# Step 3: two buffers for the head output, a later normalisation of the previous head, and a re-packed scratch layout

A Trainium2 kernel in raw Bass, reviewed for correctness before it was run.

## The reference

~~~python
import jax, jax.numpy as jnp
from jax import lax
import numpy as np
D_MODEL = 1024
BATCH = 1
SEQ = 1024
DEPTH = 1
D_MIX = D_MODEL
D_HGRN = D_MIX // 2
D_CONV = D_MIX - D_HGRN
HGRN_HEAD_DIM = 128
HGRN_HEADS = D_HGRN // HGRN_HEAD_DIM
CHUNK = 64
CONV_WIDTH = 31
CONV_PAD = CONV_WIDTH // 2
N_IN = 5 * D_HGRN + 2 * D_CONV
PEER_HEADS = 8
PEER_KEYS = 128
PEER_EXPERTS = PEER_KEYS * PEER_KEYS
PEER_TOPK = 16
PEER_DKEY = 256
PEER_HALF = PEER_DKEY // 2
PEER_BLOCK = 128
EPS = 1e-6
kernel_name = 'hgrn2_conformer_peer_hybrid_encoder'
def _rmsnorm(x, g):
    xf = x.astype(jnp.float32)
    y = xf * lax.rsqrt(jnp.mean(xf * xf, axis=-1, keepdims=True) + EPS)
    return (y * g.astype(jnp.float32)).astype(x.dtype)
def _modulate(h, shift, scale):
    return h * (1 + scale[:, None, :]) + shift[:, None, :]
def _chunk_recurrence(q, k, v, logf):
    nb, nh, L, dk = q.shape
    dv = v.shape[-1]
    nc = L // CHUNK
    q = q.reshape(nb, nh, nc, CHUNK, dk)
    k = k.reshape(nb, nh, nc, CHUNK, dk)
    logf = logf.reshape(nb, nh, nc, CHUNK, dk)
    v = v.reshape(nb, nh, nc, CHUNK, dv)
    b = jnp.cumsum(logf, axis=3)
    b_ref = b[:, :, :, CHUNK // 2 - 1:CHUNK // 2, :]
    b_last = b[:, :, :, -1:, :]
    qr = q * jnp.exp(b - b_ref)
    kr = k * jnp.exp(b_ref - b)
    scores = jnp.einsum('bhntd,bhnsd->bhnts', qr, kr)
    incl = jnp.tril(jnp.ones((CHUNK, CHUNK), dtype=bool))
    scores = jnp.where(incl, scores, 0.0)
    o_intra = jnp.einsum('bhnts,bhnsv->bhntv', scores, v)
    u = jnp.einsum('bhnsd,bhnsv->bhndv', k * jnp.exp(b_last - b), v)
    a = jnp.exp(b_last[:, :, :, 0, :])
    def step(S, inp):
        a_n, u_n = inp
        return a_n[..., None] * S + u_n, S
    S0 = jnp.zeros((nb, nh, dk, dv), jnp.float32)
    _, S_prev = lax.scan(step, S0, (jnp.moveaxis(a, 2, 0), jnp.moveaxis(u, 2, 0)))
    S_prev = jnp.moveaxis(S_prev, 0, 2)
    o_inter = jnp.einsum('bhntd,bhndv->bhntv', q * jnp.exp(b), S_prev)
    return (o_intra + o_inter).reshape(nb, nh, L, dv)
def _hgrn2(q_raw, ff_raw, fb_raw, i_raw, g_raw, lb_fwd, lb_bwd, norm_g):
    nb, L, _ = q_raw.shape
    f32 = jnp.float32
    def heads(t):
        return t.astype(f32).reshape(nb, L, HGRN_HEADS, HGRN_HEAD_DIM).transpose(0, 2, 1, 3)
    q = jax.nn.silu(heads(q_raw))
    v = heads(i_raw)
    def gates(f_raw, lb):
        z = heads(f_raw)
        lbh = lb.astype(f32).reshape(1, HGRN_HEADS, 1, HGRN_HEAD_DIM)
        logf = jnp.log(lbh + (1 - lbh) * jax.nn.sigmoid(z))
        k = (1 - lbh) * jax.nn.sigmoid(-z)
        return k, logf
    k_f, logf_f = gates(ff_raw, lb_fwd)
    k_b, logf_b = gates(fb_raw, lb_bwd)
    o_f = _chunk_recurrence(q, k_f, v, logf_f)
    flip = lambda t: jnp.flip(t, axis=2)
    o_b = flip(_chunk_recurrence(flip(q), flip(k_b), flip(v), flip(logf_b)))
    o = (o_f + o_b).transpose(0, 2, 1, 3)
    o = o * lax.rsqrt(jnp.mean(o * o, axis=-1, keepdims=True) + EPS)
    o = o * norm_g.astype(f32).reshape(HGRN_HEADS, HGRN_HEAD_DIM)
    o = o.reshape(nb, L, D_HGRN) * jax.nn.silu(g_raw.astype(f32))
    return o.astype(q_raw.dtype)
def _conv_module(a, gate, w, bias, ln_g, ln_b):
    h = a * jax.nn.sigmoid(gate)
    h = lax.conv_general_dilated(
        h, w[:, None, :].astype(h.dtype), window_strides=(1,),
        padding=[(CONV_PAD, CONV_PAD)], dimension_numbers=('NWC', 'WIO', 'NWC'),
        feature_group_count=D_CONV) + bias
    hf = h.astype(jnp.float32)
    mu = jnp.mean(hf, axis=-1, keepdims=True)
    var = jnp.mean(jnp.square(hf - mu), axis=-1, keepdims=True)
    hf = (hf - mu) * lax.rsqrt(var + EPS) * ln_g.astype(jnp.float32) + ln_b.astype(jnp.float32)
    return jax.nn.silu(hf).astype(a.dtype)
def _peer(h, wq, keys1, keys2, u_tab, v_tab):
    nb, L, D = h.shape
    q = (h @ wq).reshape(nb, L, PEER_HEADS, PEER_DKEY)
    q1, q2 = q[..., :PEER_HALF], q[..., PEER_HALF:]
    s1 = jnp.einsum('blhd,kd->blhk', q1, keys1).astype(jnp.float32)
    s2 = jnp.einsum('blhd,kd->blhk', q2, keys2).astype(jnp.float32)
    v1, i1 = lax.top_k(s1, PEER_TOPK)
    v2, i2 = lax.top_k(s2, PEER_TOPK)
    cand = (v1[..., :, None] + v2[..., None, :]).reshape(nb, L, PEER_HEADS, PEER_TOPK * PEER_TOPK)
    sc, ci = lax.top_k(cand, PEER_TOPK)
    e = (jnp.take_along_axis(i1, ci // PEER_TOPK, axis=-1) * PEER_KEYS
         + jnp.take_along_axis(i2, ci % PEER_TOPK, axis=-1))
    w = jax.nn.softmax(sc, axis=-1)
    T = nb * L
    nsel = PEER_HEADS * PEER_TOPK
    hb = h.reshape(T // PEER_BLOCK, PEER_BLOCK, D)
    eb = e.reshape(T // PEER_BLOCK, PEER_BLOCK, nsel)
    wb = w.reshape(T // PEER_BLOCK, PEER_BLOCK, nsel)
    def block(args):
        hx, ex, wx = args
        u_sel = u_tab[ex]
        act = jax.nn.gelu(jnp.einsum('td,tjd->tj', hx, u_sel).astype(jnp.float32), approximate=False)
        coef = (wx * act).astype(hx.dtype)
        return jnp.einsum('tj,tjd->td', coef, v_tab[ex])
    y = lax.map(block, (hb, eb, wb))
    return y.reshape(nb, L, D)
def setup_inputs(seed: int = 0) -> dict:
    key = jax.random.key(seed)
    ks = jax.random.split(key, 24)
    nrm = jax.random.normal
    f32 = jnp.float32
    Dm = D_MODEL
    return {
        'x': nrm(ks[0], (BATCH, SEQ, Dm), f32),
        'c': nrm(ks[1], (BATCH, Dm), f32),
        'ada_w': nrm(ks[2], (DEPTH, Dm, 6 * Dm), f32) * (0.5 * Dm ** -0.5),
        'ada_b': nrm(ks[3], (DEPTH, 6 * Dm), f32) * 0.02,
        'norm_mix_g': 1.0 + 0.05 * nrm(ks[4], (DEPTH, Dm), f32),
        'w_in': nrm(ks[5], (DEPTH, Dm, N_IN), f32) * Dm ** -0.5,
        'lb_gamma_fwd': 0.1 * nrm(ks[6], (DEPTH + 1, D_HGRN), f32),
        'lb_gamma_bwd': 0.1 * nrm(ks[7], (DEPTH + 1, D_HGRN), f32),
        'hgrn_norm_g': 1.0 + 0.05 * nrm(ks[8], (DEPTH, D_HGRN), f32),
        'conv_w': nrm(ks[9], (DEPTH, CONV_WIDTH, D_CONV), f32) * CONV_WIDTH ** -0.5,
        'conv_b': 0.02 * nrm(ks[10], (DEPTH, D_CONV), f32),
        'conv_ln_g': 1.0 + 0.05 * nrm(ks[11], (DEPTH, D_CONV), f32),
        'conv_ln_b': 0.02 * nrm(ks[12], (DEPTH, D_CONV), f32),
        'w_out': nrm(ks[13], (DEPTH, D_MIX, Dm), f32) * D_MIX ** -0.5,
        'norm_ffn_g': 1.0 + 0.05 * nrm(ks[14], (DEPTH, Dm), f32),
        'peer_wq': nrm(ks[15], (DEPTH, Dm, PEER_HEADS * PEER_DKEY), f32) * Dm ** -0.5,
        'peer_keys1': nrm(ks[16], (DEPTH, PEER_KEYS, PEER_HALF), f32) * PEER_HALF ** -0.5,
        'peer_keys2': nrm(ks[17], (DEPTH, PEER_KEYS, PEER_HALF), f32) * PEER_HALF ** -0.5,
        'peer_u': nrm(ks[18], (DEPTH, PEER_EXPERTS, Dm), f32) * Dm ** -0.5,
        'peer_v': nrm(ks[19], (DEPTH, PEER_EXPERTS, Dm), f32),
        'final_ada_w': nrm(ks[20], (Dm, 2 * Dm), f32) * (0.5 * Dm ** -0.5),
        'final_ada_b': 0.02 * nrm(ks[21], (2 * Dm,), f32),
        'final_norm_g': 1.0 + 0.05 * nrm(ks[22], (Dm,), f32),
    }
def reference(x, c, ada_w, ada_b, norm_mix_g, w_in, lb_gamma_fwd, lb_gamma_bwd, hgrn_norm_g,
              conv_w, conv_b, conv_ln_g, conv_ln_b, w_out, norm_ffn_g, peer_wq, peer_keys1,
              peer_keys2, peer_u, peer_v, final_ada_w, final_ada_b, final_norm_g):
    c_act = jax.nn.silu(c)
    lb_fwd_all = jnp.cumsum(jax.nn.softmax(lb_gamma_fwd.astype(jnp.float32), axis=0), axis=0)
    lb_bwd_all = jnp.cumsum(jax.nn.softmax(lb_gamma_bwd.astype(jnp.float32), axis=0), axis=0)
    splits = [D_HGRN, 2 * D_HGRN, 3 * D_HGRN, 4 * D_HGRN, 5 * D_HGRN, 5 * D_HGRN + D_CONV]
    h = x
    for l in range(DEPTH):
        mod = c_act @ ada_w[l] + ada_b[l]
        sh1, sc1, g1, sh2, sc2, g2 = jnp.split(mod, 6, axis=-1)
        hn = _modulate(_rmsnorm(h, norm_mix_g[l]), sh1, sc1)
        proj = hn @ w_in[l]
        q_r, ff_r, fb_r, i_r, g_r, c_a, c_g = jnp.split(proj, splits, axis=-1)
        o_h = _hgrn2(q_r, ff_r, fb_r, i_r, g_r, lb_fwd_all[l], lb_bwd_all[l], hgrn_norm_g[l])
        o_c = _conv_module(c_a, c_g, conv_w[l], conv_b[l], conv_ln_g[l], conv_ln_b[l])
        mix = jnp.concatenate([o_h, o_c], axis=-1) @ w_out[l]
        h = h + g1[:, None, :] * mix
        hn2 = _modulate(_rmsnorm(h, norm_ffn_g[l]), sh2, sc2)
        ffn = _peer(hn2, peer_wq[l], peer_keys1[l], peer_keys2[l], peer_u[l], peer_v[l])
        h = h + g2[:, None, :] * ffn
    fsh, fsc = jnp.split(c_act @ final_ada_w + final_ada_b, 2, axis=-1)
    return _modulate(_rmsnorm(h, final_norm_g), fsh, fsc)
_drawn_inputs = setup_inputs
def setup_inputs(seed=0):
    import zlib
    import numpy as np
    out = dict(_drawn_inputs(seed))
    spreads = {}
    factors = {'norm_mix_g': 2.798,
     'lb_gamma_fwd': 8.0,
     'lb_gamma_bwd': 8.0,
     'hgrn_norm_g': 3.813,
     'conv_b': 16.163,
     'conv_ln_g': 11.946,
     'conv_ln_b': 29.683,
     'norm_ffn_g': 3.073}
    for name, (base, spread) in spreads.items():
        noise = np.random.default_rng([zlib.crc32(name.encode()), seed]).standard_normal(out[name].shape)
        drawn = base * np.exp(spread * noise) if base else spread * noise
        out[name] = __import__('jax').numpy.asarray(drawn.astype(out[name].dtype))
    for name, factor in factors.items():
        out[name] = (out[name] * factor).astype(out[name].dtype)
    return out
~~~

## The kernel before

This version passed the check below.

Parts that the change does not touch are left out, as marked.

~~~python
from contextlib import ExitStack
import numpy as np
import concourse.bass as bass
from concourse import mybir
F32 = mybir.dt.float32
BF16 = mybir.dt.bfloat16
F32R = mybir.dt.float32r
U32 = mybir.dt.uint32
I32 = mybir.dt.int32
ALU = mybir.AluOpType
ACT = mybir.ActivationFunctionType
AX = mybir.AxisListType
P = 128
T = 1024
D = 1024
DC = D // P
HALF = 512
HEADS = 4
CHUNK = 64
NCH = T // CHUNK
CONV_W = 31
PAD = CONV_W // 2
CONV_C = 4
DCONV = CONV_C * P
PROJ_HEAD = 5
HEAD_TILES = ([(x, 0) for x in ("ff", "fb", "q", "v")]
# ... lines 27 to 29 left out
MADE = 4
PH = 8
KEYS = 128
TOPK = 16
NB = T // P
WT = 32
EPS = 1e-6
LOWEST = -3.0e38
COL = {}
# ... lines 39 to 44 left out
NCOL = _at
KB = 1024
BASE = 16512
# ... lines 48 to 50 left out
CB = 7 * KB
class Mem:
    pass
def two(ap):
    return ap.rearrange("p (h t) -> p h t", h=2)
def rev(ap, back):
    return ap[:, ::-1] if back else ap
def constants(nc, m, io, sem):
    dma = sem("cols_in")
    with nc.Block() as block:
        @block.sync
        def _(sp):
            sp.dma_start(m.cols[:, :], io["cols"]).then_inc(dma, 16)
            sp.dma_start(m.keysT[:, :, :], io["keysT"]).then_inc(dma, 16)
            sp.wait_ge(dma, 32)
# ... lines 66 to 86 left out
def step1(nc, m, io, sem):
# ... lines 88 to 97 left out
    with ctx:
        m.hold = ExitStack()
        ps = m.ps = [m.hold.enter_context(nc.psum_tensor(f"s1_ps{v}", [P, T], F32)) for v in range(2)]
        ps_mod = ctx.enter_context(nc.psum_tensor("s1_mod", [P, 2 * DC], F32))
        ps_ss = ctx.enter_context(nc.psum_tensor("s1_ss", [P, T], F32))
# ... lines 103 to 122 left out
        def _(act):
            act.activation(m.cact[:, :], col("c"), ACT.Silu).then_inc(cact_done, 1)
            for k in range(DC):
                act.wait_ge(x_in[k], 16)
                if k >= 2:
                    act.wait_ge(sq_used, k - 1)
                act.activation(sq[:, k % 2, :], x[:, k, :], ACT.Square).then_inc(sq_ready, 1)
            act.wait_ge(lbx, 1)
            act.activation(lbt[:, 4:8, :], lbt[:, 0:4, :], ACT.Exp).then_inc(lbe, 1)
            act.wait_ge(inv_ready, 1)
            act.activation(r[:, :], r[:, :], ACT.Sqrt).then_inc(r_ready, 1)
            for v in range(2):
                act.wait_ge(row_ready, v + 1)
                act.activation(rows[0:1, v, :], ps[v][0:1, :], ACT.Copy).then_inc(row_taken, 1)
            for n in range(2):
                act.wait_ge(w_in[n], 16)
                act.activation(m.w_hi[n][:, :, :].rearrange("p k m -> p (k m)"), raw[:, n, :], ACT.Copy)\
                    .then_inc(w_rounded, 1)
            for k in range(DC):
                act.wait_ge(y_ready, k + 1)
                act.activation(m.hn_hi[:, :, k, :], two(x[:, k, :]), ACT.Copy).then_inc(hi_ready, 1)
        @block.gpsimd
        def _(pool):
# ... lines 146 to 182 left out
        def _(dve):
# ... lines 184 to 223 left out
            for k in range(DC - 2, DC):
                remainder(k)
def raw_weights(m, name, raw_at):
    return [m.at(f"{name}_raw{s}", [P, DC, P], F32, raw_at + s * 4 * KB) for s in range(2)]
class Weights:
# ... lines 229 to 241 left out
    def round(self, act, pair, s):
        act.wait_ge(self.arrived[s], pair * 16 + 16)
        act.wait_ge(self.used, pair * 2 + s + 1)
        act.activation(self.hi[s][:, :, :], self.raw[s][:, :, :], ACT.Copy).then_inc(self.rounded, 1)
    def remainder(self, pool, pair, s):
        pool.wait_ge(self.rounded, pair * 2 + s + 1)
# ... lines 248 to 267 left out
def step2(nc, m, io, sem):
    at, col = m.at, m.col
    A_SLOTS, A_PER = 5, 12
# ... lines 271 to 282 left out
    with ctx:
        w = Weights(m, sem, "s2w", raw_weights(m, "s2w", f + 30 * KB))
        ps = m.ps
        ps_mu = ctx.enter_context(nc.psum_tensor("s2_mu", [P, T], F32))
        ps_var = ctx.enter_context(nc.psum_tensor("s2_var", [P, T], F32))
# ... lines 288 to 315 left out
        def _(act):
# ... lines 317 to 331 left out
            def take_row(v):
                act.wait_ge(row_ready, v + 1)
                act.activation(vec[0:1, v, :], (ps_mu, ps_var)[v % 2][0:1, :], ACT.Copy).then_inc(row_taken, 1)
            act.sem_inc(sig_ready, 1)
            for c in range(CONV_C):
# ... lines 337 to 346 left out
            for c in range(CONV_C):
                act.wait_ge(d_ready, c + 1)
                if c >= 2:
                    act.wait_ge(sq_used, c - 1)
                act.activation(sq[c % 2][:, :], acc[:, c, :], ACT.Square).then_inc(sq_ready, 1)
            act.wait_ge(var_ready, 1)
            act.activation(r[:, :], ps_var[:, :], ACT.Sqrt, scale=1.0 / DCONV, bias=m.eps[:, 0:1]).then_inc(r_ready, 1)
            for c in range(CONV_C):
# ... lines 355 to 358 left out
                act.drain()
                act.dma_start(m.mix[HEADS + c], acc[:, c, :]).then_inc(stored, 16)
            w.round(act, CONV_C + 2, 1)
            take(3)
            act.wait_ge(stored, 16 * CONV_C)
        @block.gpsimd
        def _(pool):
# ... lines 366 to 369 left out
        def _(pe):
# ... lines 371 to 385 left out
            for c in range(CONV_C):
                if c:
                    w.ready(pe, c, 0)
                    pe.wait_ge(sig_ready, c + 1)
                    project(pe, ps[0], w.hi[0], w.lo[0], m.hn_hi, m.hn_lo).then_inc(w.used, 1)
                    w.ready(pe, c, 1)
                    pe.wait_ge(glu_done, c + 1)
                    project(pe, ps[1], w.hi[1], w.lo[1], m.hn_hi, m.hn_lo).then_inc(w.used, 1)
                ada_rows(range(c * A_PER, (c + 1) * A_PER))
            def head_tile(n):
# ... lines 396 to 400 left out
                else:
                    pe.wait_ge(evac, n - 1)
                project(pe, ps[n % 2], w.hi[n % 2], w.lo[n % 2], m.hn_hi, m.hn_lo).then_inc(w.used, 1)
            def means(cs):
                for c in cs:
# ... lines 406 to 420 left out
            for c in range(CONV_C):
                pe.wait_ge(sq_ready, c + 1)
                for h in range(2):
                    mm = pe.matmul(ps_var[:, h * HALF:(h + 1) * HALF], m.ones[:, :],
                                   sq[c % 2][:, h * HALF:(h + 1) * HALF], start=(c == 0), stop=(c == CONV_C - 1))
                mm.then_inc(sq_used, 1)
            pe.drain().then_inc(var_ready, 1)
# ... lines 428 to 432 left out
        def _(dve):
            dve.sem_inc(glu_done, 1)
            dve.memset(hp[:, 0:PAD], 0.0)
            dve.memset(hp[:, PAD + T:T + 2 * PAD], 0.0)
            cw = m.cols[:, COL["conv_w"][0]:COL["conv_w"][1]].rearrange("p (c k) -> p c k", c=CONV_C)
            bias = m.cols[:, COL["conv_b"][0]:COL["conv_b"][1]]
            for c in range(CONV_C):
                dve.wait_ge(sig_ready, c + 2)
# ... lines 441 to 450 left out
            for c in range(CONV_C):
                dve.scalar_tensor_tensor(acc[:, c, :], ps_mu[:, :], -1.0 / DCONV, acc[:, c, :], ALU.mult, ALU.add)\
                   .then_inc(d_ready, 1)
            dve.wait_ge(r_ready, 1)
            dve.reciprocal(r[:, :], r[:, :])
            dve.drain()
            for c in range(CONV_C):
                dve.tensor_tensor(acc[:, c, :], acc[:, c, :], r[:, :], ALU.mult).then_inc(xr, 1)
            dve.wait_ge(mod_ready, 1)
            dve.tensor_tensor(m.mods[:, 2:8, :], ps[0][:, 0:6 * DC].rearrange("p (v k) -> p v k", v=6),
                              col("mod_b")[:, 2 * DC:].rearrange("p (v k) -> p v k", v=6), ALU.add)
            dve.drain()
            for v, g in ((4, "g_ffn"), (7, "g_fin")):
                dve.scalar_tensor_tensor(m.mods[:, v, :], m.mods[:, v, :], 1.0, col(g), ALU.add, ALU.mult)
def step3(nc, m, io, sem):
    at = m.at
    W = 4 * KB
    f = [F0 + n * W for n in range(18)]
    low, kk, q, vT = m.head.low, m.head.kk, m.head.q, m.head.vT
    vtok = at("s3_vtok", [P, NB, P], F32, f[7])
    qe = [at(f"s3_qe{d}", [P, T], F32, f[8 + 4 * d]) for d in range(2)]
    ku = [at(f"s3_ku{d}", [P, T], F32, f[9 + 4 * d]) for d in range(2)]
    qr = [at(f"s3_qr{d}", [P, T], F32, f[10 + 4 * d]) for d in range(2)]
    kr = [at(f"s3_kr{d}", [P, T], F32, f[11 + 4 * d]) for d in range(2)]
    reset, o = at("s3_reset", [P, T], F32, f[16]), at("s3_o", [P, T], F32, f[17])
    e = R0 + 80 * KB
    state = [at(f"s3_state{d}", [P, NCH, P], F32, e + 8 * KB * d) for d in range(2)]
    st = [at(f"s3_st{d}", [P, NB, P], F32, e + 16 * KB + W * d) for d in range(2)]
    kt = [at(f"s3_kt{d}", [P, NB, P], F32, e + 24 * KB + W * d) for d in range(2)]
    sq = at("s3_sq", [P, T], F32, e + 24 * KB)
    r = at("s3_r", [P, T], F32, e + 41 * KB)
    dec = at("s3_dec", [P, 2, NCH], F32, e + 32 * KB)
    g = at("s3_g", [P, T], F32, f[6])
    ctx = ExitStack()
    with ctx:
        m.hold.close()
        w = Weights(m, sem, "s3w", raw_weights(m, "s3w", e + 33 * KB))
        m.hold = ExitStack()
        ps = m.ps = [m.hold.enter_context(nc.psum_tensor(f"s3_ps{s}", [P, T], F32)) for s in range(2)]
        po = ctx.enter_context(nc.psum_tensor("s3_po", [P, T], F32))
        pm = [ctx.enter_context(nc.psum_tensor(f"s3_pm{s}", [P, HALF], F32)) for s in range(2)]
        const, evac = sem("s3_const"), sem("s3_evac")
        k_ready = [sem(f"s3_k_r{d}") for d in range(2)]
        log_ready = [sem(f"s3_log{d}") for d in range(2)]
        prep = [sem(f"s3_prep{d}") for d in range(2)]
        powers = [sem(f"s3_pow{d}") for d in range(2)]
        ku_power = [sem(f"s3_kup{d}") for d in range(2)]
        ku_ready = [sem(f"s3_ku_r{d}") for d in range(2)]
        factors = [sem(f"s3_fac{d}") for d in range(2)]
        q_ready, v_ready, g_ready = sem("s3_q_r"), sem("s3_v_r"), sem("s3_g_r")
        v_turned, vtok_ready = sem("s3_vturn"), sem("s3_vtok_r")
        pm_ready = [sem(f"s3_pm_r{s}") for s in range(2)]
        pm_used = [sem(f"s3_pm_u{s}") for s in range(2)]
        o_ready, o_copied, sq_ready = sem("s3_o_r"), sem("s3_o_c"), sem("s3_sq_r")
        mix_hi, lo_pool, lo_dve, mixed = sem("s3_mix_hi"), sem("s3_lo_pool"), sem("s3_lo_dve"), sem("s3_mixed")
        mix_in = [sem(f"s3_mix_in{i}") for i in range(2 * HEADS - 1)]
        next_in = sem("s3_next_in")
        inv, root, done, stored = sem("s3_inv"), sem("s3_root"), sem("s3_done"), sem("s3_stored")
        block = ctx.enter_context(nc.Block())
        W0, NT = 2 * CONV_C + MADE, len(HEAD_TILES) - MADE
        def allowed(quad, d):
# ... lines 512 to 514 left out
        def place(part, d, odd, i):
            first = odd if d == 0 else 1 - odd
            n = 4 * part + 2 * i + first
            return n, (NCH - 1 - n if d else n)
        FROM_DRAM = [HEADS + c for c in range(CONV_C)] + list(range(HEADS - 1))
        raw = [at(f"s3_mix{i}", [P, T], F32, f[n]) for i, n in enumerate((0, 1, 2, 3, 4, 5, 9))]
# ... lines 521 to 525 left out
        def _(sp):
# ... lines 527 to 533 left out
            for i, k in enumerate(FROM_DRAM):
                if k < HEADS:
                    sp.wait_ge(stored, 16 * (k + 1))
                sp.dma_start(raw[i][:, :], m.mix[k]).then_inc(mix_in[i], 16)
            sp.wait_ge(o_ready, HEADS)
            for i in range(2):
# ... lines 540 to 543 left out
        def _(pool):
            pool.memset(reset[:, :], 1.0)
            pool.drain()
            pool.memset(reset[:, 0::CHUNK], 0.0)
            for d in range(2):
                pool.memset(st[d][:, :, :], 0.0)
# ... lines 550 to 554 left out
            for i, k in enumerate(FROM_DRAM):
                if i % 2 == 0:
                    pool.wait_ge(mix_hi, i + 1)
                    pool.tensor_tensor(m.hn_lo[:, :, k, :], two(raw[i][:, :]), m.hn_hi[:, :, k, :].bitcast(F32),
                                       ALU.subtract).then_inc(lo_pool, 1)
        @block.tensor
        def _(pe):
            def project_part(kind, h, ks):
                n = tile_of(kind, h)
                if 0 in ks:
                    w.ready(pe, n // 2, n % 2)
                    if n >= 2:
                        pe.wait_ge(evac, n - 1)
                mm = project(pe, ps[n % 2], w.hi[n % 2], w.lo[n % 2], m.hn_hi, m.hn_lo, ks)
                if DC - 1 in ks:
                    mm.then_inc(w.used, 1)
# ... lines 571 to 573 left out
            def recurrence(h):
# ... lines 575 to 587 left out
                for b in range(NB):
                    mm = pe.transpose(po[:, b * P:(b + 1) * P], vT[:, b * P:(b + 1) * P], m.ident[:, :])
                mm.then_inc(v_turned, 1)
                for d in range(2):
# ... lines 592 to 620 left out
                for b in range(NB):
                    c = slice(b * P, (b + 1) * P)
                    pe.matmul(po[:, c], vtok[:, b, :], st[0][:, b, :], start=True, stop=False)
                    pe.matmul(po[:, c], vtok[:, b, :], st[1][:, b, :], start=False, stop=False)
                    for n in (2 * b, 2 * b + 1):
                        t = slice(n * CHUNK, (n + 1) * CHUNK)
                        pe.matmul(po[:, t], state[0][:, n, :], qe[0][:, t], start=False, stop=False)
                        mm = pe.matmul(po[:, t], state[1][:, NCH - 1 - n, :], qe[1][:, t], start=False, stop=(n % 2 == 1))
                mm.then_inc(o_ready, 1)
            def sums(h):
                pe.wait_ge(sq_ready, h + 1)
                for b in range(2):
                    pe.matmul(pm[b][:, :], m.ones[:, :], sq[:, b * HALF:(b + 1) * HALF],
                              start=True, stop=True).then_inc(pm_ready[b], 1)
            w.begin(pe)
# ... lines 636 to 646 left out
            def mix_part(k):
                for n in range(2):
                    mm = project(pe, ps[n], w.hi[n], w.lo[n], m.hn_hi, m.hn_lo, (k,), first=FROM_DRAM[0], last=HEADS - 1)
                return mm
            for n in range(2):
# ... lines 652 to 666 left out
        def _(act):
# ... lines 668 to 689 left out
            def value(h):
                n = tile_of("v", h)
                act.wait_ge(w.used, n + 3)
                if h:
                    act.wait_ge(v_turned, h)
                act.activation(vT[:, :], ps[n % 2][:, :], ACT.Copy)
                act.drain().then_inc(v_ready, 1)
                act.sem_inc(evac, 1)
                round_tile(n + 2)
            def gate(h):
                n = tile_of("g", h)
                act.wait_ge(w.used, n + 3)
                if h:
                    act.wait_ge(done, h)
                act.activation(g[:, :], ps[n % 2][:, :], ACT.Silu)
                act.drain().then_inc(g_ready, 1)
                act.sem_inc(evac, 1)
                round_tile(n + 2)
            def power(h, d):
                act.wait_ge(prep[d], h + 1)
                last = CHUNK - 1 if d == 0 else 0
                act.activation(ku[d][:, :], ku[d][:, :], ACT.Exp).then_inc(ku_power[d], 1)
                act.activation(kr[d][:, :], qr[d][:, :], ACT.Exp, scale=-1.0)
                act.activation(dec[:, d, :], qe[d][:, last::CHUNK], ACT.Exp)
                act.drain()
                act.activation(qr[d][:, :], qr[d][:, :], ACT.Exp)
                act.activation(qe[d][:, :], qe[d][:, :], ACT.Exp)
                act.drain().then_inc(powers[d], 1)
            def root_of(h):
                act.wait_ge(inv, h + 1)
                act.activation(r[:, :], r[:, :], ACT.Sqrt)
                act.drain().then_inc(root, 1)
            def last_root():
                for b in range(2):
                    act.wait_ge(pm_ready[b], 9 * HEADS)
                    act.activation(r[:, b * HALF:(b + 1) * HALF], pm[b][:, :], ACT.Sqrt, scale=1.0 / P,
                                   bias=m.eps[:, 0:1])
                act.drain().then_inc(root, 1)
            def square_of(h):
                act.wait_ge(o_copied, h + 1)
                act.activation(sq[:, :], o[:, :], ACT.Square)
                act.drain().then_inc(sq_ready, 1)
            def logs(h):
                for d in range(2):
                    act.activation(low[d][:, :], low[d][:, :], ACT.Ln, scale=m.omlb[:, d, h:h + 1],
                                   bias=m.lb[:, d, h:h + 1])
                    act.drain().then_inc(log_ready[d], 1)
            for made in (*k_ready, q_ready, v_ready):
                act.sem_inc(made, 1)
            logs(0)
            power(0, 0)
            power(0, 1)
            for h in range(HEADS):
                nxt = h + 1 < HEADS
                if nxt:
                    forget(h + 1, 0)
                    forget(h + 1, 1)
                    query(h + 1)
                act.wait_ge(v_turned, h + 1)
                act.activation(vtok[:, :, :], po[:, :].rearrange("p (b v) -> p b v", b=NB), ACT.Copy)
                act.drain().then_inc(vtok_ready, 1)
                if h:
                    root_of(h - 1)
                for d in range(2):
                    for half in range(2):
                        act.wait_ge(pm_ready[half], 9 * h + d + 1)
                        act.activation(kt[d][:, 4 * half:4 * half + 4, :],
                                       pm[half][:, :].rearrange("p (b v) -> p b v", b=4), ACT.Copy)
                        act.drain().then_inc(pm_used[half], 1)
                if h:
                    act.wait_ge(done, h)
                    act.dma_start(m.mix[h - 1], o[:, :]).then_inc(stored, 16)
                if nxt:
                    if h + 2 < HEADS:
                        value(h + 1)
                    logs(h + 1)
                gate(h)
                if not nxt:
                    act.wait_ge(w.used, NT + 2)
                    for i, k in enumerate(FROM_DRAM):
                        act.wait_ge(mix_in[i], 16)
                        act.activation(m.hn_hi[:, :, k, :], two(raw[i][:, :]), ACT.Copy).then_inc(mix_hi, 1)
                square_of(h)
                if nxt:
                    power(h + 1, 0)
                    if h + 2 == HEADS:
                        value(h + 1)
                if nxt:
                    power(h + 1, 1)
            last_root()
            act.wait_ge(done, HEADS)
            act.activation(m.hn_hi[:, :, HEADS - 1, :], two(o[:, :]), ACT.Copy).then_inc(mix_hi, 1)
            act.wait_ge(stored, 16 * (HEADS - 1))
        @block.vector
        def _(dve):
            chunks = lambda ap: ap.rearrange("p (n c) -> p n c", c=CHUNK)
            def prepare(h):
                for d in range(2):
                    mid, last = (CHUNK // 2 - 1, CHUNK - 1) if d == 0 else (CHUNK // 2, 0)
                    dve.wait_ge(k_ready[d], h + 1)
                    dve.tensor_scalar(kk[d][:, :], kk[d][:, :], m.omlb[:, d, h:h + 1], None, ALU.mult)
                    if h:
                        dve.wait_ge(o_ready, h)
                    elif d == 0:
                        dve.wait_ge(const, 1)
                    dve.wait_ge(log_ready[d], h + 1)
                    dve.tensor_tensor_scan(rev(qe[d][:, :], d), reset[:, :], rev(low[d][:, :], d), 0.0,
                                           ALU.mult, ALU.add)
                    dve.drain()
                    b = chunks(qe[d][:, :])
                    spread = lambda i: b[:, :, i:i + 1].broadcast_to([P, NCH, CHUNK])
                    dve.tensor_tensor(chunks(qr[d][:, :]), b, spread(mid), ALU.subtract)
                    dve.tensor_tensor(chunks(ku[d][:, :]), spread(last), b, ALU.subtract)
                    dve.drain().then_inc(prep[d], 1)
            def finish(h):
                if h + 1 < HEADS:
                    dve.reciprocal(r[:, :], r[:, :])
                    dve.drain().then_inc(inv, 1)
                    dve.wait_ge(root, h + 1)
                else:
                    dve.wait_ge(root, h + 1)
                    dve.reciprocal(r[:, :], r[:, :])
                    dve.drain()
                dve.wait_ge(g_ready, h + 1)
                dve.tensor_tensor(o[:, :], o[:, :], r[:, :], ALU.mult)
                dve.drain()
                gain = COL["g_hgrn"][0] + h
                dve.scalar_tensor_tensor(o[:, :], o[:, :], m.cols[:, gain:gain + 1], g[:, :], ALU.mult, ALU.mult)
                dve.drain().then_inc(done, 1)
            prepare(0)
            for h in range(HEADS):
                dve.wait_ge(q_ready, h + 1)
                for d in range(2):
                    dve.wait_ge(ku_power[d], h + 1)
                    dve.tensor_tensor(ku[d][:, :], ku[d][:, :], kk[d][:, :], ALU.mult).then_inc(ku_ready[d], 1)
                    dve.wait_ge(powers[d], h + 1)
                    dve.tensor_tensor(kr[d][:, :], kr[d][:, :], kk[d][:, :], ALU.mult)
                    dve.tensor_tensor(qr[d][:, :], qr[d][:, :], q[:, :], ALU.mult)
                    dve.tensor_tensor(qe[d][:, :], qe[d][:, :], q[:, :], ALU.mult)
                    dve.drain().then_inc(factors[d], 1)
                if h:
                    finish(h - 1)
                for d in range(2):
                    for half in range(2):
                        dve.wait_ge(pm_ready[half], 9 * h + 3 + d)
                        for quad in range(4):
                            rows, t0, t1 = allowed(quad, d)
                            mask = m.mask[rows, d:d + 1, t0:t1].broadcast_to([32, 4, t1 - t0])
                            dve.copy_predicated(st[d][rows, 4 * half:4 * half + 4, t0:t1], mask,
                                                pm[half][rows, :].rearrange("p (b t) -> p b t", b=4)[:, :, t0:t1])
                        dve.drain().then_inc(pm_used[half], 1)
                for part in range(4):
                    for odd in range(2):
                        dve.wait_ge(pm_ready[odd], 9 * h + 5 + part)
                    for j in range(4):
                        for d in range(2):
                            n = 4 * part + j
                            c = NCH - 1 - n if d else n
                            if n < NCH - 1:
                                slot = 2 * d + j // 2
                                dve.scalar_tensor_tensor(state[d][:, n + 1, :], state[d][:, n, :], dec[:, d, c:c + 1],
                                                         pm[c % 2][:, slot * P:(slot + 1) * P], ALU.mult, ALU.add)
                        dve.drain()
                    for odd in range(2):
                        dve.drain().then_inc(pm_used[odd], 1)
                if h + 1 == HEADS:
                    for i, k in enumerate(FROM_DRAM):
                        if i % 2:
                            dve.wait_ge(mix_hi, i + 1)
                            dve.tensor_tensor(m.hn_lo[:, :, k, :], two(raw[i][:, :]), m.hn_hi[:, :, k, :].bitcast(F32),
                                              ALU.subtract).then_inc(lo_dve, 1)
                dve.wait_ge(o_ready, h + 1)
                if h:
                    dve.wait_ge(stored, 16 * h)
                dve.tensor_copy(o[:, :], po[:, :])
                dve.drain().then_inc(o_copied, 1)
                if h + 1 < HEADS:
                    prepare(h + 1)
                    for b in range(2):
                        dve.wait_ge(pm_ready[b], 9 * h + 9)
                        dve.tensor_scalar(r[:, b * HALF:(b + 1) * HALF], pm[b][:, :], 1.0 / P, EPS, ALU.mult, ALU.add)
                        dve.drain().then_inc(pm_used[b], 1)
            finish(HEADS - 1)
            dve.wait_ge(mix_hi, len(FROM_DRAM) + 1)
            dve.tensor_tensor(m.hn_lo[:, :, HEADS - 1, :], two(o[:, :]), m.hn_hi[:, :, HEADS - 1, :].bitcast(F32),
                              ALU.subtract).then_inc(lo_dve, 1)
def step4(nc, m, io, sem):
    at = m.at
    h1 = at("s4_h1", [P, DC, T], F32, F0)
    x = m.next_x
    sq = at("s4_sq", [P, 2, T], F32, F0 + 56 * KB)
    y = at("s4_y", [P, DC, T], F32, R0 + 80 * KB)
    r = at("s4_r", [P, T], F32, F0 + 64 * KB)
    ctx = ExitStack()
    with ctx:
        w = Weights(m, sem, "s4w", m.next_w)
        ps = m.ps
        ps_q = m.ps_q = [m.hold.enter_context(nc.psum_tensor(f"s4_q{s}", [P, HALF], F32)) for s in range(2)]
        ps_ss = ctx.enter_context(nc.psum_tensor("s4_ss", [P, T], F32))
        x_in = [sem(f"s4_x_in{s}") for s in range(2)]
        h1_ready, sq_ready, sq_used = (sem(f"s4_{n}") for n in ("h1r", "sqr", "squ"))
        ss_ready, root, xn_ready, y_hi, y_lo, stored = (sem(f"s4_{n}") for n in ("ss", "root", "xn", "yhi", "ylo", "st"))
        block = ctx.enter_context(nc.Block())
        @block.sync
        def _(sp):
            for k in range(2, DC):
                if k >= 4:
                    w.load(sp, k // 2, k % 2, io["w_out"][k])
                sp.wait_ge(h1_ready, k - 1)
# ... lines 899 to 901 left out
            for k in range(DC):
                sp.wait_ge(h1_ready, k + 1)
                sp.dma_start(m.h1[k], h1[:, k, :]).then_inc(stored, 16)
            sp.wait_ge(stored, 16 * DC)
        @block.scalar
        def _(act):
            w.round(act, 1, 0)
            w.round(act, 1, 1)
            for k in range(DC):
# ... lines 911 to 913 left out
                if k >= 2:
                    act.wait_ge(sq_used, k - 1)
                act.activation(sq[:, k % 2, :], h1[:, k, :], ACT.Square).then_inc(sq_ready, 1)
            act.wait_ge(ss_ready, 1)
            act.activation(r[:, :], ps_ss[:, :], ACT.Sqrt, scale=1.0 / D, bias=m.eps[:, 0:1]).then_inc(root, 1)
            for k in range(DC):
                act.wait_ge(xn_ready, k + 1)
                act.activation(m.hn_hi[:, :, k, :], two(y[:, k, :]), ACT.Identity, bias=m.mods[:, 3, k:k + 1])\
                   .then_inc(y_hi, 1)
        @block.gpsimd
# ... lines 924 to 927 left out
        def _(pe):
            def sums(k):
                pe.wait_ge(sq_ready, k + 1)
                for h in range(2):
                    mm = pe.matmul(ps_ss[:, h * HALF:(h + 1) * HALF], m.ones[:, :],
                                   sq[:, k % 2, h * HALF:(h + 1) * HALF], start=(k == 0), stop=(k == DC - 1))
                mm.then_inc(sq_used, 1)
            w.begin(pe)
# ... lines 936 to 939 left out
            for k in range(2, DC):
                w.ready(pe, k // 2, k % 2)
                pe.wait_ge(h1_ready, k - 1)
                project(pe, ps[k % 2], w.hi[k % 2], w.lo[k % 2], m.hn_hi, m.hn_lo).then_inc(w.used, 1)
                if k == 2:
                    sums(0)
# ... lines 946 to 950 left out
            for k in range(DC):
                pe.wait_ge(y_lo, k + 1)
                for s in range(2):
                    project(pe, ps_q[s], w.hi[s], w.lo[s], m.hn_hi, m.hn_lo, (k,), (0,))
            pe.drain()
        @block.vector
        def _(dve):
# ... lines 958 to 965 left out
            def remainder(k):
                dve.wait_ge(y_hi, k + 1)
                dve.scalar_tensor_tensor(m.hn_lo[:, :, k, :], two(y[:, k, :]), m.mods[:, 3, k:k + 1],
                                         m.hn_hi[:, :, k, :].bitcast(F32), ALU.add, ALU.subtract).then_inc(y_lo, 1)
            for k in range(DC):
                dve.scalar_tensor_tensor(y[:, k, :], h1[:, k, :], m.mods[:, 4, k:k + 1], r[:, :], ALU.mult, ALU.mult)\
# ... lines 972 to 976 left out
def step5(nc, m, io, sem):
# ... lines 978 to 981 left out
    with ctx:
        w = Weights(m, sem, "s5w", raw_weights(m, "s5w", F0 + 16 * KB))
        ps = m.ps_q
        pk = [ctx.enter_context(nc.psum_tensor(f"s5_pk{s}", [P, HALF], F32)) for s in range(2)]
# ... lines 986 to 1006 left out
        def _(pe):
# ... lines 1008 to 1012 left out
            with pe.Fori(1, PH) as h:
                for s in range(2):
                    w.ready(pe, h, s)
                    pe.wait_ge(q_ready, h * 2 + s + 1)
                    project(pe, ps[s], w.hi[s], w.lo[s], m.hn_hi, m.hn_lo, halves=(0,)).then_inc(w.used, 1)
                    if s:
                        scores(pe, h, 0)
                scores(pe, h, 1)
        @block.scalar
        def _(act):
            def query(h, s, again=True):
                act.wait_ge(w.used, h * 2 + s + 3)
                if again:
                    act.wait_ge(sc_made, h * 2 + s - 1)
                act.activation(q[s][:, :], ps[s][:, :], ACT.Copy).then_inc(q_ready, 1)
            def store(h, s):
                act.wait_ge(sc_taken, h * 2 + s + 3)
                act.dma_start(m.scores[0:SPARSE, :, bass.ds(h * 2 + s, 1), :].rearrange("b p c k -> p (b c) k"),
                              sc[:, s, :, :]).then_inc(stored[s], 16)
            query(0, 0, again=False)
            w.round(act, 1, 0)
# ... lines 1034 to 1048 left out
            for s in range(2):
                act.wait_ge(stored[s], 16 * PH)
        @block.vector
        def _(dve):
            dve.sem_inc(sc_taken, 2)
            for h in range(PH):
                for s in range(2):
                    dve.wait_ge(sc_made, h * 2 + s + 1)
                    if h:
                        dve.wait_ge(stored[s], h * 16)
                    dve.tensor_copy(sc[:, s, :, :], pk[s][:, :].rearrange("p (b k) -> p b k", b=SPARSE))\
                       .then_inc(sc_taken, 1)
# ... lines 1061 to 1064 left out
CAND_RANGES = ((0, 1, 16), (1, 4, 8), (4, 8, 4), (8, 16, 1))
CANDS = sum((a1 - a0) * nb for a0, a1, nb in CAND_RANGES)
# ... lines 1067 to 1080 left out
PICK_STEPS = 6
# ... lines 1082 to 1122 left out
SPARSE = 4
RANKED = (0, 1, 4, 2, 5, 6, 3, 7)
MADE_PICKS = 2
QT = 2 * PH
DENSE = (4, 5, 6, 7)
RING = 8
SIDE = 2
SIDE_ROWS = 40
# ... lines 1131 to 1144 left out
V_LEAD = 6
SPARSE_OPS = 2 * SPARSE * P - SIDE_ROWS
RANK_AT, RANK_TILES = 2, 17
HOT_AT, HOT_TILES = (24, 55, 80, 106), (26, 22, 22, 16)
SIDE_AT, SIDE_TILES = 26, 74
# ... lines 1150 to 1166 left out
def step6(nc, m, io, sem):
    at = m.at
    UR = 4
    VG, VR = 4, 2
    CR = 8
    GR = 6
    WG = 8
# ... lines 1174 to 1223 left out
    with ctx:
        pu = ctx.enter_context(nc.psum_tensor("s6_pu", [P, 2, HALF], F32))
        pw = ctx.enter_context(nc.psum_tensor("s6_pw", [P, 2, HALF], F32))
        ph = ctx.enter_context(nc.psum_tensor("s6_ph", [P, D], F32))
        py = ctx.enter_context(nc.psum_tensor("s6_py", [P, D], F32))
# ... lines 1229 to 1254 left out
        UNITS = 33
# ... lines 1256 to 1260 left out
        UNTIL_V = sparse_by(KEYS - 1)
# ... lines 1262 to 1264 left out
        def _(sp):
# ... lines 1266 to 1326 left out
            for h in (1, 0):
                for k in range(DC):
                    sp.wait_ge(done[h], k + 1)
                    sp.dma_start(io["out"][k][:, h * HALF:(h + 1) * HALF], y[:, h, k, :]).then_inc(stored[h], 16)
            for h in range(2):
                sp.wait_ge(stored[h], 16 * DC)
        @block.gpsimd
        def _(pool):
# ... lines 1335 to 1481 left out
        def _(act):
# ... lines 1483 to 1491 left out
            def dense_query(i):
                act.wait_ge(u_done, i + 1)
                if i >= 2:
                    act.wait_ge(sd_made, i - 1)
                act.activation(gst[i % 2][:, :], pu[:, i % 2, :], ACT.Copy).then_inc(gelu_done, 1)
            def take_scores(i):
                act.wait_ge(sd_made, i + 1)
# ... lines 1499 to 1542 left out
            def diagonal(j):
                if j == 0:
                    act.wait_ge(coef_ready, 1)
                if j >= 4:
                    act.wait_ge(side_done, j - 3)
                act.activation(diag[j % 4][:, :], m.ident[:, :], ACT.Copy, scale=dot[0][:, j:j + 1]).then_inc(diag_ready, 1)
            def take_y():
                act.wait_ge(side_done, SIDE_ROWS)
                act.activation(hB[:, 0, :], py[:, :], ACT.Copy).then_inc(y_taken, 1)
            softmax(0)
            for i, (b, src) in enumerate(((3, pu[:, :, :].rearrange("p a t -> p (a t)")),
                                          (2, pw[:, :, :].rearrange("p a t -> p (a t)")), (1, py[:, :]))):
                act.wait_ge(h_turned, i + 1)
                act.activation(hB[:, b, :], src, ACT.Copy).then_inc(h_kept, 1)
            done_rows = 0
            for n in range(-QT, KEYS):
# ... lines 1559 to 1585 left out
            def square(h, ks):
                for k in ks:
                    act.wait_ge(h2_ready[h], k + 1)
                    act.activation(sq[h][:, k, :], y[:, h, k, :], ACT.Square).then_inc(sq_ready[h], 1)
            def take_turned(b):
                act.wait_ge(y_turned, b + 1)
# ... lines 1592 to 1594 left out
                o.then_inc(y_out, 1)
            def root_of(h):
                act.wait_ge(ss_ready[h], 1)
                act.activation(spread[h][:, :], ss[h], ACT.Sqrt, scale=1.0 / D, bias=m.eps[:, 0:1]).then_inc(root[h], 1)
# ... lines 1599 to 1605 left out
            for h in (1, 0):
                for k in range(DC):
                    act.wait_ge(xn_ready[h], k + 1)
                    act.activation(y[:, h, k, :], y[:, h, k, :], ACT.Identity, bias=m.mods[:, 6, k:k + 1])\
                       .then_inc(done[h], 1)
        @block.vector
        def _(dve):
# ... lines 1613 to 1795 left out
            LEAD = 6
# ... lines 1797 to 1827 left out
STEPS = (step1, step2, step3, step4, step5, step6)
def encoder_layer(nc, io, out, steps=6, scratch="Internal"):
    m = Mem()
    m.at = lambda name, shape, dt, off: nc.alloc_sbuf_tensor_at(name, shape, dt, offset=off)
    m.arena = nc.alloc_sbuf_tensor("arena", [P, (C0 + CB - BASE) // 4], F32)
# ... lines 1833 to 1859 left out
    dram = lambda name, shape: nc.dram_tensor(name, shape, F32, kind=scratch).ap()
# ... lines 1861 to 1865 left out
    for n, step in enumerate((constants,) + STEPS[:steps]):
        sems = []
        def sem(name):
            sems.append(nc.alloc_semaphore(name))
# ... lines 1870 to 1873 left out
def kernel(**inputs):
# ... lines 1875 to 1878 left out
    io = {k: nc.dram_tensor(f"in_{k}", v.shape, mybir.dt.from_np(v.dtype), kind="ExternalInput").ap()
          for k, v in arrays.items()}
    out = nc.dram_tensor("out_T", (DC, P, T), F32, kind="ExternalOutput").ap()
# ... lines 1882 to 1917 left out
~~~

## The change

The change takes the normalisation of head h-1 off the front of head h's critical path. `finish(h - 1)` on the vector engine moves behind head h's score masks and state updates. `root_of(h - 1)` and the store to `m.mix` on the scalar engine move behind the `kt` copies, `value` and `logs`. Because head h-1's output now lives longer, `o` becomes two buffers chosen by `h % 2`, and the wait for the old store is relaxed by one head. Raw weights, `r` and `dec` are moved so that the second `o` fits.

~~~diff
--- before.py
+++ after.py
@@ -471,21 +471,22 @@
     qe = [at(f"s3_qe{d}", [P, T], F32, f[8 + 4 * d]) for d in range(2)]
     ku = [at(f"s3_ku{d}", [P, T], F32, f[9 + 4 * d]) for d in range(2)]
     qr = [at(f"s3_qr{d}", [P, T], F32, f[10 + 4 * d]) for d in range(2)]
     kr = [at(f"s3_kr{d}", [P, T], F32, f[11 + 4 * d]) for d in range(2)]
-    reset, o = at("s3_reset", [P, T], F32, f[16]), at("s3_o", [P, T], F32, f[17])
     e = R0 + 80 * KB
+    reset = at("s3_reset", [P, T], F32, f[16])
+    o = [at(f"s3_o{v}", [P, T], F32, (f[17], e + 44 * KB)[v]) for v in range(2)]
     state = [at(f"s3_state{d}", [P, NCH, P], F32, e + 8 * KB * d) for d in range(2)]
     st = [at(f"s3_st{d}", [P, NB, P], F32, e + 16 * KB + W * d) for d in range(2)]
     kt = [at(f"s3_kt{d}", [P, NB, P], F32, e + 24 * KB + W * d) for d in range(2)]
     sq = at("s3_sq", [P, T], F32, e + 24 * KB)
-    r = at("s3_r", [P, T], F32, e + 41 * KB)
-    dec = at("s3_dec", [P, 2, NCH], F32, e + 32 * KB)
+    r = at("s3_r", [P, T], F32, e + 40 * KB)
+    dec = at("s3_dec", [P, 2, NCH], F32, C0 + CB)
     g = at("s3_g", [P, T], F32, f[6])
     ctx = ExitStack()
     with ctx:
         m.hold.close()
-        w = Weights(m, sem, "s3w", raw_weights(m, "s3w", e + 33 * KB))
+        w = Weights(m, sem, "s3w", raw_weights(m, "s3w", e + 32 * KB))
         m.hold = ExitStack()
         ps = m.ps = [m.hold.enter_context(nc.psum_tensor(f"s3_ps{s}", [P, T], F32)) for s in range(2)]
         po = ctx.enter_context(nc.psum_tensor("s3_po", [P, T], F32))
         pm = [ctx.enter_context(nc.psum_tensor(f"s3_pm{s}", [P, HALF], F32)) for s in range(2)]
@@ -726,9 +727,9 @@
                                    bias=m.eps[:, 0:1])
                 act.drain().then_inc(root, 1)
             def square_of(h):
                 act.wait_ge(o_copied, h + 1)
-                act.activation(sq[:, :], o[:, :], ACT.Square)
+                act.activation(sq[:, :], o[h % 2][:, :], ACT.Square)
                 act.drain().then_inc(sq_ready, 1)
             def logs(h):
                 for d in range(2):
                     act.activation(low[d][:, :], low[d][:, :], ACT.Ln, scale=m.omlb[:, d, h:h + 1],
@@ -747,23 +748,22 @@
                     query(h + 1)
                 act.wait_ge(v_turned, h + 1)
                 act.activation(vtok[:, :, :], po[:, :].rearrange("p (b v) -> p b v", b=NB), ACT.Copy)
                 act.drain().then_inc(vtok_ready, 1)
-                if h:
-                    root_of(h - 1)
                 for d in range(2):
                     for half in range(2):
                         act.wait_ge(pm_ready[half], 9 * h + d + 1)
                         act.activation(kt[d][:, 4 * half:4 * half + 4, :],
                                        pm[half][:, :].rearrange("p (b v) -> p b v", b=4), ACT.Copy)
                         act.drain().then_inc(pm_used[half], 1)
-                if h:
-                    act.wait_ge(done, h)
-                    act.dma_start(m.mix[h - 1], o[:, :]).then_inc(stored, 16)
                 if nxt:
                     if h + 2 < HEADS:
                         value(h + 1)
                     logs(h + 1)
+                if h:
+                    root_of(h - 1)
+                    act.wait_ge(done, h)
+                    act.dma_start(m.mix[h - 1], o[(h - 1) % 2][:, :]).then_inc(stored, 16)
                 gate(h)
                 if not nxt:
                     act.wait_ge(w.used, NT + 2)
                     for i, k in enumerate(FROM_DRAM):
@@ -777,9 +777,9 @@
                 if nxt:
                     power(h + 1, 1)
             last_root()
             act.wait_ge(done, HEADS)
-            act.activation(m.hn_hi[:, :, HEADS - 1, :], two(o[:, :]), ACT.Copy).then_inc(mix_hi, 1)
+            act.activation(m.hn_hi[:, :, HEADS - 1, :], two(o[(HEADS - 1) % 2][:, :]), ACT.Copy).then_inc(mix_hi, 1)
             act.wait_ge(stored, 16 * (HEADS - 1))
         @block.vector
         def _(dve):
             chunks = lambda ap: ap.rearrange("p (n c) -> p n c", c=CHUNK)
@@ -810,12 +810,12 @@
                     dve.wait_ge(root, h + 1)
                     dve.reciprocal(r[:, :], r[:, :])
                     dve.drain()
                 dve.wait_ge(g_ready, h + 1)
-                dve.tensor_tensor(o[:, :], o[:, :], r[:, :], ALU.mult)
+                dve.tensor_tensor(o[h % 2][:, :], o[h % 2][:, :], r[:, :], ALU.mult)
                 dve.drain()
                 gain = COL["g_hgrn"][0] + h
-                dve.scalar_tensor_tensor(o[:, :], o[:, :], m.cols[:, gain:gain + 1], g[:, :], ALU.mult, ALU.mult)
+                dve.scalar_tensor_tensor(o[h % 2][:, :], o[h % 2][:, :], m.cols[:, gain:gain + 1], g[:, :], ALU.mult, ALU.mult)
                 dve.drain().then_inc(done, 1)
             prepare(0)
             for h in range(HEADS):
                 dve.wait_ge(q_ready, h + 1)
@@ -826,10 +826,8 @@
                     dve.tensor_tensor(kr[d][:, :], kr[d][:, :], kk[d][:, :], ALU.mult)
                     dve.tensor_tensor(qr[d][:, :], qr[d][:, :], q[:, :], ALU.mult)
                     dve.tensor_tensor(qe[d][:, :], qe[d][:, :], q[:, :], ALU.mult)
                     dve.drain().then_inc(factors[d], 1)
-                if h:
-                    finish(h - 1)
                 for d in range(2):
                     for half in range(2):
                         dve.wait_ge(pm_ready[half], 9 * h + 3 + d)
                         for quad in range(4):
@@ -851,18 +849,20 @@
                                                          pm[c % 2][:, slot * P:(slot + 1) * P], ALU.mult, ALU.add)
                         dve.drain()
                     for odd in range(2):
                         dve.drain().then_inc(pm_used[odd], 1)
+                if h:
+                    finish(h - 1)
                 if h + 1 == HEADS:
                     for i, k in enumerate(FROM_DRAM):
                         if i % 2:
                             dve.wait_ge(mix_hi, i + 1)
                             dve.tensor_tensor(m.hn_lo[:, :, k, :], two(raw[i][:, :]), m.hn_hi[:, :, k, :].bitcast(F32),
                                               ALU.subtract).then_inc(lo_dve, 1)
                 dve.wait_ge(o_ready, h + 1)
-                if h:
-                    dve.wait_ge(stored, 16 * h)
-                dve.tensor_copy(o[:, :], po[:, :])
+                if h >= 2:
+                    dve.wait_ge(stored, 16 * (h - 1))
+                dve.tensor_copy(o[h % 2][:, :], po[:, :])
                 dve.drain().then_inc(o_copied, 1)
                 if h + 1 < HEADS:
                     prepare(h + 1)
                     for b in range(2):
@@ -870,9 +870,9 @@
                         dve.tensor_scalar(r[:, b * HALF:(b + 1) * HALF], pm[b][:, :], 1.0 / P, EPS, ALU.mult, ALU.add)
                         dve.drain().then_inc(pm_used[b], 1)
             finish(HEADS - 1)
             dve.wait_ge(mix_hi, len(FROM_DRAM) + 1)
-            dve.tensor_tensor(m.hn_lo[:, :, HEADS - 1, :], two(o[:, :]), m.hn_hi[:, :, HEADS - 1, :].bitcast(F32),
+            dve.tensor_tensor(m.hn_lo[:, :, HEADS - 1, :], two(o[(HEADS - 1) % 2][:, :]), m.hn_hi[:, :, HEADS - 1, :].bitcast(F32),
                               ALU.subtract).then_inc(lo_dve, 1)
 def step4(nc, m, io, sem):
     at = m.at
     h1 = at("s4_h1", [P, DC, T], F32, F0)
~~~

## The check

The check is the build for the chip, then a run in the instruction-level simulator with its race detector on. The run must end, and the outputs must be finite and agree with the reference within bounds. The ways it can end:

A. it passes
B. a data race: two accesses to the same memory (SBUF, PSUM or DRAM) that nothing orders, a PSUM bank conflict among them
C. a semaphore race: a wait that different increments can meet, or an increment or clear that is not ordered with a wait and can change what the wait sees
D. deadlock or hang: instructions wait on each other for ever, whether the build finds the cycle, the simulator stops, or the run times out
E. NaN or inf turns up in an output or on the way
F. wrong values: finite, but they differ from the reference by more than the check allows
G. a read of memory that was never written or still holds another tile's data, or an access out of bounds
H. the build refuses the kernel: no space, an operand or instruction that the hardware rules do not allow, or a check of the builder such as low-precision accumulation
I. the chip stops the program with an error

## The review, before the run

**Layout.** The scratch above `e` now holds raw weights at 32–40 KB, `r` at 40–44 KB and `o[1]` at 44–48 KB, with no overlap. `dec` takes 2·16·4 = 128 bytes at `C0 + CB`, just past the arena. The region offsets are hidden. 80 + 48 + 72 + 7 KB above `BASE = 16512` ends at 228480, and 224 KiB is 229376, so 896 bytes would remain. `power` writes both `dec` rows before the states read them. What lies at e+45..48 KB, and where `m.next_w` and `m.next_x` sit, cannot be seen. Step 4's own tensors leave f[10..13] as the natural place for the latter two.

**Data in `o`.**
- `square_of(h)` reads `o[h % 2]`. Its result passes through `sq_ready`, `sums` and `pm_ready` 9h+9 before `finish(h)` rewrites that buffer. Safe.
- The last head uses `o[1]` in the copy to `hn_hi` and in the subtract. Consistent.

**`r`, `g`, `dec`, `st`, `kt`.**
- `r` is rewritten after `finish(h - 1)` in vector program order. `last_root` comes after scalar waited for `done` 3. Safe.
- `gate(h)` still waits for `done` h, so `g` is not overwritten early.
- `sq` aliases `kt[0]`, and tensor program order still covers this.

**Deadlock.** Scalar now waits for `inv` h only after vector has finished head h's four parts.
- Those parts need `kt` copies, masks and states, all of which come earlier on both engines.
- Projecting tile n needs tile n-2 evacuated. `gate(h)`, tile 5h+4 for the first heads, therefore gates only fb(h+2), which should belong to the next head.
- - `value(h + 1)` ahead of `root_of` needs a projection and `v_turned`.
- At h = 3 the `mix_hi` waits come after `finish(2)`. No cycle was found, although the tensor filler schedule is hidden.

**Counts.** `inv` reaches 3, `root` 4, `done` 4 and `stored` 48. Every wait can be met.

**The semaphore `stored`.** This is the place that deserves the least trust. One semaphore counts three stores, each `.then_inc(stored, 16)`.

Before the change, vector waited `16 * h` before each copy into the single `o`. Store h+1 is issued only after `done` h+1, which came after that wait. At most one store was in flight, and 16, 32 and 48 each named one completed store.

After the change the order is as follows.
- Store 1 (head 0) is issued in scalar's trip 1, after `done` 1.
- In vector's trip 1 nothing waits for it, because of `if h >= 2`.
- In vector's trip 2, `finish(1)` raises `done` to 2. Only after that does `dve.wait_ge(stored, 16 * (h - 1))` ask for 16.
- Scalar issues store 2 as soon as `done` is 2, and no wait on that path covers the completion of store 1.

Stores 1 and 2 can therefore both be in flight while vector waits for 16, and increments of store 2 can help meet that wait. The Trainium skill's DMA page says that completion is not FIFO per issuing engine and asks for one semaphore per in-flight slot.

Meeting the wait wrongly would let head 2 overwrite `o[0]` while it is being stored. Trip 3 has the same fault: it waits for 32 while store 3 may be in flight.

`sp.wait_ge(stored, 16 * (k + 1))` on the sync queue, which guards re-reading `m.mix[0]` and `m.mix[1]`, is ambiguous in the same way.

Real timing probably hides this, since the stores are a whole head apart and the values would come out right. A detector that reasons about order should still object. The rest of the visible code avoids this shape: `mix_in` and `x_in` have one semaphore per transfer or slot, step 5 has `stored[s]`, and shared counters are waited on only for their total. Two `stored` semaphores by parity, or a wait for store h-1 before issuing store h, would close it.

**Numerics.** The operations on each value are unchanged.

Chances: A 25%, B 8%, C 57%, D 4%, E 1%, F 2%, G 1%, H 2%, I 0%.

Forecast: C.

## The result

The version failed with a semaphore race.

~~~text
SemaphoreRace: DVE (I-4371) waits for semaphore $148 s3_stored >= 16, which can be met by Activation (I-3810) (incremented it to 16) and also by Activation (I-3887) (incremented it to 32): on hardware the wait may pass after either.
~~~

## The repair

A later version passed the same check. Against the failing version:

~~~diff
--- before.py
+++ after.py
@@ -500,19 +500,20 @@
         factors = [sem(f"s3_fac{d}") for d in range(2)]
         q_ready, v_ready, g_ready = sem("s3_q_r"), sem("s3_v_r"), sem("s3_g_r")
         v_turned, vtok_ready = sem("s3_vturn"), sem("s3_vtok_r")
         pm_ready = [sem(f"s3_pm_r{s}") for s in range(2)]
         pm_used = [sem(f"s3_pm_u{s}") for s in range(2)]
         o_ready, o_copied, sq_ready = sem("s3_o_r"), sem("s3_o_c"), sem("s3_sq_r")
         mix_hi, lo_pool, lo_dve, mixed = sem("s3_mix_hi"), sem("s3_lo_pool"), sem("s3_lo_dve"), sem("s3_mixed")
         mix_in = [sem(f"s3_mix_in{i}") for i in range(2 * HEADS - 1)]
         next_in = sem("s3_next_in")
-        inv, root, done, stored = sem("s3_inv"), sem("s3_root"), sem("s3_done"), sem("s3_stored")
+        inv, root, done = sem("s3_inv"), sem("s3_root"), sem("s3_done")
+        stored = [sem(f"s3_stored{v}") for v in range(2)]
         block = ctx.enter_context(nc.Block())
         W0, NT = 2 * CONV_C + MADE, len(HEAD_TILES) - MADE
         def allowed(quad, d):
             t0 = quad // 2 * CHUNK + (quad % 2 * 32 if d == 0 else 0)
             t1 = quad // 2 * CHUNK + (CHUNK if d == 0 else quad % 2 * 32 + 32)
             return slice(32 * quad, 32 * quad + 32), t0, t1
         def place(part, d, odd, i):
             first = odd if d == 0 else 1 - odd
             n = 4 * part + 2 * i + first
@@ -528,19 +529,19 @@
             with sp.Fori(1, NT // 2) as n:
                 for s in range(2):
                     w.load(sp, n, s, io["w_in"][bass.ds(n * 2 + W0 + s, 1)].rearrange("a p k m -> p (a k) m"))
             for s in range(2):
                 w.load(sp, NT // 2, s, io["w_out"][s])
             for b in range(2):
                 sp.wait_ge(pm_ready[b], 9 * (HEADS - 1) + 4)
             for i, k in enumerate(FROM_DRAM):
                 if k < HEADS:
-                    sp.wait_ge(stored, 16 * (k + 1))
+                    sp.wait_ge(stored[k % 2], 16 * (k // 2 + 1))
                 sp.dma_start(raw[i][:, :], m.mix[k]).then_inc(mix_in[i], 16)
             sp.wait_ge(o_ready, HEADS)
             for i in range(2):
                 sp.dma_start(next_x[:, i, :], io["xT"][i]).then_inc(next_in, 16)
                 sp.dma_start(next_w[i][:, :, :], io["w_out"][2 + i]).then_inc(next_in, 16)
             sp.wait_ge(next_in, 64)
         @block.gpsimd
         def _(pool):
             pool.memset(reset[:, :], 1.0)
@@ -756,36 +757,37 @@
                                        pm[half][:, :].rearrange("p (b v) -> p b v", b=4), ACT.Copy)
                         act.drain().then_inc(pm_used[half], 1)
                 if nxt:
                     if h + 2 < HEADS:
                         value(h + 1)
                     logs(h + 1)
                 if h:
                     root_of(h - 1)
                     act.wait_ge(done, h)
-                    act.dma_start(m.mix[h - 1], o[(h - 1) % 2][:, :]).then_inc(stored, 16)
+                    act.dma_start(m.mix[h - 1], o[(h - 1) % 2][:, :]).then_inc(stored[(h - 1) % 2], 16)
                 gate(h)
                 if not nxt:
                     act.wait_ge(w.used, NT + 2)
                     for i, k in enumerate(FROM_DRAM):
                         act.wait_ge(mix_in[i], 16)
                         act.activation(m.hn_hi[:, :, k, :], two(raw[i][:, :]), ACT.Copy).then_inc(mix_hi, 1)
                 square_of(h)
                 if nxt:
                     power(h + 1, 0)
                     if h + 2 == HEADS:
                         value(h + 1)
                 if nxt:
                     power(h + 1, 1)
             last_root()
             act.wait_ge(done, HEADS)
             act.activation(m.hn_hi[:, :, HEADS - 1, :], two(o[(HEADS - 1) % 2][:, :]), ACT.Copy).then_inc(mix_hi, 1)
-            act.wait_ge(stored, 16 * (HEADS - 1))
+            for h in range(HEADS - 3, HEADS - 1):
+                act.wait_ge(stored[h % 2], 16 * (h // 2 + 1))
         @block.vector
         def _(dve):
             chunks = lambda ap: ap.rearrange("p (n c) -> p n c", c=CHUNK)
             def prepare(h):
                 for d in range(2):
                     mid, last = (CHUNK // 2 - 1, CHUNK - 1) if d == 0 else (CHUNK // 2, 0)
                     dve.wait_ge(k_ready[d], h + 1)
                     dve.tensor_scalar(kk[d][:, :], kk[d][:, :], m.omlb[:, d, h:h + 1], None, ALU.mult)
                     if h:
@@ -854,19 +856,19 @@
                     finish(h - 1)
                 if h + 1 == HEADS:
                     for i, k in enumerate(FROM_DRAM):
                         if i % 2:
                             dve.wait_ge(mix_hi, i + 1)
                             dve.tensor_tensor(m.hn_lo[:, :, k, :], two(raw[i][:, :]), m.hn_hi[:, :, k, :].bitcast(F32),
                                               ALU.subtract).then_inc(lo_dve, 1)
                 dve.wait_ge(o_ready, h + 1)
                 if h >= 2:
-                    dve.wait_ge(stored, 16 * (h - 1))
+                    dve.wait_ge(stored[h % 2], 16 * (h // 2))
                 dve.tensor_copy(o[h % 2][:, :], po[:, :])
                 dve.drain().then_inc(o_copied, 1)
                 if h + 1 < HEADS:
                     prepare(h + 1)
                     for b in range(2):
                         dve.wait_ge(pm_ready[b], 9 * h + 9)
                         dve.tensor_scalar(r[:, b * HALF:(b + 1) * HALF], pm[b][:, :], 1.0 / P, EPS, ALU.mult, ALU.add)
                         dve.drain().then_inc(pm_used[b], 1)
             finish(HEADS - 1)
~~~

## Why

**The fault.** All three stores of step 3 count on one semaphore: `act.dma_start(m.mix[h - 1], o[(h - 1) % 2][:, :]).then_inc(stored, 16)`. Scalar issues them in its trips h = 1, 2 and 3, and they bring `stored` to 16, 32 and 48. Each is issued after `act.wait_ge(done, h)`, and `done` is raised to h by `finish(h - 1)` on the vector engine.

Before the change, vector trip h called `finish(h - 1)` early and then waited `dve.wait_ge(stored, 16 * h)` before its copy into `o`. Store h+1 needs `done` h+1, which vector raises only in trip h+1, after that wait. At most one store was in flight, so each value named one store.

The change gave `o` two buffers and relaxed the wait to `if h >= 2:` and `dve.wait_ge(stored, 16 * (h - 1))`. It kept the single counter. Vector then runs as follows.

1. In trip 1 there is no wait on `stored`. Scalar's trip 1 has issued head 0's store, which will bring the count to 16.
2. In trip 2, `finish(1)` raises `done` to 2. Scalar's trip 2 may now issue head 1's store, which brings the count to 32. Scalar does not wait for the first store to complete.
3. Later in trip 2, vector waits for `stored >= 16` before it copies into `o[0]`, which head 0's store reads.

This is the wait in the message. Of the values vector waits for (16 in trip 2, 32 in trip 3), only trip 2's is 16. The increments "to 16" and "to 32" are the stores of heads 0 and 1. Head 1's increments are ordered neither behind the wait nor behind the completion of head 0's store, so the count does not say that head 0's store has finished.

**The repair.** `stored = [sem(f"s3_stored{v}") for v in range(2)]` gives each `o` buffer its own count, and the store now increments `stored[(h - 1) % 2]`. Heads 0 and 2 use `stored[0]`, and head 1 uses `stored[1]`.

- Vector's trip 2 waits for `stored[0]` at 16. The next increment of that counter is head 2's store. It needs `done` 3, which vector raises in trip 3, after this wait.
- Vector's trip 3 waits for `stored[1]` at 16, and only head 1's store increments that counter.

This is a cure. Each of these two waits now names the store that reads the buffer about to be overwritten.

The sync queue's `sp.wait_ge(stored, 16 * (k + 1))` had to be rewritten for the split. For k = 2 it now asks for the total of `stored[0]`, and for k = 1 the total of `stored[1]`. For k = 0 it asks for 16 on `stored[0]`. It stands behind `pm_ready` at 31, which the visible code suggests comes after vector's own wait on that store; the tensor lines that would prove it are left out.

Scalar's final wait was for the total, 48, and was unambiguous before. It is rewritten only because the counter was split. Nothing in the repair is unrelated. It leaves the new layout, the second `o` and the later `finish(h - 1)` as they were, and the check passes with them.

**Not settled.** The tool printed one message. The sync-queue waits for 16 and 32, and vector's wait for 32 in trip 3, look ambiguous in the same way, but no run shows them reported. Keeping one semaphore and making scalar wait for the previous store before issuing the next would also order the counts; not run.

## On a chip

It could do harm. The Trainium skill's DMA page says that a store's increments come from separate engines and that two transfers in flight on one semaphore can meet a wait before the first has fully landed. Head 2's copy could then overwrite `o[0]` while head 0's store still reads it, though by the code that needs a store to lag by about a whole head, and nothing shown says it happens.

## The review in hindsight

The forecast was C, and the review named the wait that the tool reported. The deciding step was to count how many stores can be in flight before and after the change: "no wait on that path covers the completion of store 1". It placed `finish(1)` before vector's wait in trip 2 and saw that `done` 2 releases the second store first. Its first proposed cure, two semaphores by parity, is the repair that passed.

One statement goes a little beyond its argument: "Trip 3 has the same fault". Vector's trip 3 first passes the `mix_hi` waits, and the one for i = 5 leads through `mix_in[5]` to the sync queue's own wait for 32. The trip 3 wait therefore leans on that sync wait, which is itself ambiguous. The conclusion probably holds, but the path was not traced, and the single message does not confirm it.

## What to carry to other kernels

When a buffer is doubled and the wait that guards its reuse is moved back by one trip, recount how many transfers on the guarding semaphore can be in flight at that wait. A shared count that named one transfer while only one was outstanding stops doing so once the next can be issued with nothing ordering it after the first one's completion. Give each buffer slot its own semaphore, as the Trainium skill's DMA page advises, and rewrite every waiter on the old count, including those on other queues. Then check, slot by slot, that a slot's next transfer cannot be issued before its last one has been waited for.
